# A change to a kernel

A Trainium2 kernel in raw Bass. Each change is traced through the code before it is run; then its result is given, and at the end why.

## The inputs

From the reference program:

~~~python
D_MODEL = 1024
BATCH = 1
SEQ = 1024
DEPTH = 1
N_MIXERS = 4
EPS = 1e-6
LN_EPS = 1e-5
CHUNK = 128
D_FF = 4 * D_MODEL
GM_WIDTH = 2 * D_MODEL
GM_GROUPS = 8
GM_GDIM = GM_WIDTH // GM_GROUPS
S5_WIDTH = D_MODEL
S5_GROUP = 16
S5_GROUPS = S5_WIDTH // S5_GROUP
S5_STATE = 64
S5_DT_MIN = 1e-3
S5_DT_MAX = 1e-1
RET_HEADS = max(4, D_MODEL // 256)
RET_DK = D_MODEL // RET_HEADS
RET_DV = 2 * RET_DK
RET_QD = RET_HEADS * RET_DK
RET_VD = RET_HEADS * RET_DV
ROPE_BASE = 10000.0
SC_WIDTH = D_MODEL
CONV_WIDTH = 3
kernel_name = "interleaved_hybrid_gmlp_s5_retnet_shortconv"
~~~

The reference program's inputs, by name, type and shape:

~~~text
x: float32 [1, 1024, 1024]
norm1_g: float32 [1, 1024]
norm2_g: float32 [1, 1024]
mlp_w1: float32 [1, 1024, 4096]
mlp_w2: float32 [1, 4096, 1024]
final_g: float32 [1024]
a_w_in: float32 [1, 1024, 4096]
a_ln_g: float32 [1, 2048]
a_ws: float32 [1, 8, 128, 128]
a_bs: float32 [1, 8, 128]
a_w_out: float32 [1, 2048, 1024]
b_w_in: float32 [0, 1024, 1024]
b_log_dt: float32 [0, 64]
b_a_re: float32 [0, 64, 64]
b_a_im: float32 [0, 64, 64]
b_b_re: float32 [0, 64, 64, 16]
b_b_im: float32 [0, 64, 64, 16]
b_c_re: float32 [0, 64, 16, 64]
b_c_im: float32 [0, 64, 16, 64]
b_d: float32 [0, 1024]
b_w_glu: float32 [0, 1024, 2048]
c_w_in: float32 [0, 1024, 6144]
c_gn_g: float32 [0, 2048]
c_w_out: float32 [0, 2048, 1024]
d_w_in: float32 [0, 1024, 3072]
d_conv_w: float32 [0, 3, 1, 1024]
d_w_out: float32 [0, 1024, 1024]
~~~

## The kernel

This version passes the check below. Parts that the changes do not touch are left out, as marked.

~~~python
from contextlib import ExitStack
import concourse.bass as bass
from concourse import mybir
F32 = mybir.dt.float32
F32R = mybir.dt.float32r
ALU = mybir.AluOpType
ACT = mybir.ActivationFunctionType
P = 128
T = 1024
D = 1024
W = 2 * D
F = 4 * D
GROUPS = 8
NB = 512
MT = T // P
KT = D // P
JT = W // P
BANKS = 8
QT = NB // P
# ... lines 20 to 24 left out
S_SINGLE = ["a11", "a12", "s2", "s1", "s3", "s4", "a22"]
S_DOUBLE = ["a11", "s1", "s2", "s4", "s3", "a12", "a22"]
COMBOS = ["a12", "s2", "s1", "s3", "s4", "a22"]
STEPPED = {0: ["a11", "a12", "s2", "s1"], 4: ["a11", "a12", "s2", "s1", "s3", "s4", "a22"]}
REGIONS = ["a11", "a12", "a22", "s2", "s3", "s4", "s1"]
# ... lines 30 to 67 left out
def trunk(nc, x, norm1_g, norm2_g, mlp_w1, mlp_w2, final_g, a_w_in, a_ln_g, a_ws, a_bs, a_w_out, out):
# ... lines 69 to 75 left out
    with ExitStack() as ctx:
        def at(name, shape, offset, dt=F32):
            return nc.alloc_sbuf_tensor_at(name, shape, dt, offset=offset)
        def sem(name):
            return ctx.enter_context(nc.semaphore(name))
        BASE = 4224
        REGION = 16384
        HALF = 8192
# ... lines 84 to 86 left out
        v0_at = ring_at + 2 * HALF
        small_at = v0_at + HALF
        def region(name):
            return BASE + REGION * REGIONS.index(name)
        high = {s: at(f"{s}_high", [P, QT, NB], region(s), F32R) for s in REGIONS}
        low = {s: at(f"{s}_low", [P, QT, NB], region(s) + HALF, F32R) for s in REGIONS}
        raw_a11 = at("raw_a11", [P, QT, NB], region("s3"))
        raw_a21 = at("raw_a21", [P, QT, NB], region("s3") + HALF)
        raw_s3 = at("raw_s3", [P, QT, NB], region("s3") + HALF)
        raw_a12 = at("raw_a12", [P, QT, NB], region("s4"))
        raw_s2 = at("raw_s2", [P, QT, NB], region("s4") + HALF)
        raw_s4 = at("raw_s4", [P, QT, NB], region("s4") + HALF)
        raw_s1 = at("raw_s1", [P, QT, NB], region("s1") + HALF)
        raw_a22 = at("raw_a22", [P, QT, NB], region("a22") + HALF)
        raw_of = {"a12": raw_a12, "s2": raw_s2, "s1": raw_s1, "s3": raw_s3, "s4": raw_s4, "a22": raw_a22}
        quad_a11 = at("quad_a11", [P, 4 * QT, P], region("a11"))
        quad_a21 = at("quad_a21", [P, 4 * QT, P], region("a22") + HALF)
        quad_a12 = at("quad_a12", [P, 4 * QT, P], region("s2"))
        quad_a22 = at("quad_a22", [P, 4 * QT, P], region("s1"))
        junk = at("junk", [P, 4, NB], region("s1"))
        junk_low = at("junk_low", [P, 4, NB], region("a22"))
        memory = at("left_and_right", [P, (r_at - BASE) // 2048, NB], BASE)
        def view(offset, blocks):
            first = (offset - BASE) // 2048
            return memory[:, first:first + blocks, :]
        quarter = [view(q_at + HALF * i, QT) for i in range(4)]
        pair_b11 = view(region("s2"), 2 * QT)
        pair_b12 = view(region("s3"), 2 * QT)
        pair_b22 = view(region("s4"), 2 * QT)
        pair_t2 = view(region("s1"), 2 * QT)
        left3 = view(region("a22"), QT)
        rows = at("rows", [P, MT, D], r_at)
        block_of = {"c11": rows[:, 0:4, 0:NB], "c12": rows[:, 0:4, NB:], "c21": rows[:, 4:8, 0:NB],
                    "c22": rows[:, 4:8, NB:]}
        ring_high = [at(f"ring_high{e}", [P, NB], ring_at + 4096 * e, F32R) for e in range(4)]
        ring_low = [at(f"ring_low{e}", [P, NB], ring_at + 4096 * e + 2048, F32R) for e in range(4)]
        pair_at = [ring_at, ring_at + HALF, region("a12"), region("a12") + HALF, region("s4")]
        pair_high = [at(f"pair_high{e}", [P, 2, NB], pair_at[e], F32R) for e in range(5)]
# ... lines 125 to 131 stand in the diff
        scratch = at("scratch", [P, 3, NB], small_at + HALF)
        tiny_at = [small_at + HALF + 6144]
        def tiny(name, shape):
            size = 4
            for s in shape[1:]:
                size *= s
            t = at(name, shape, tiny_at[0])
            tiny_at[0] += (size + 31) // 32 * 32
            return t
        ident = tiny("ident", [P, P])
        gains = tiny("gains", [P, KT + JT])
        g2_fours = tiny("g2_fours", [P, 2, QT])
        neg_g2 = tiny("neg_g2", [P, 2, QT])
        g1, ln_g = gains[:, 0:KT], gains[:, KT:]
        table_load = tiny("table_load", [P, 1])
        eps = tiny("eps", [P, 1])
        neg_g1 = tiny("neg_g1", [P, KT])
        x_sq = tiny("x_sq", [P, 2, MT])
        x_ms = tiny("x_ms", [P, MT])
        x_rms = tiny("x_rms", [P, MT])
        x_rstd = tiny("x_rstd", [P, MT])
        ln_mv = tiny("ln_mv", [P, MT, 2])
        ln_ve = tiny("ln_ve", [P, MT])
        ln_std = tiny("ln_std", [P, MT])
# ... lines 156 to 158 left out
        def later(name, shape):
# ... lines 160 to 162 left out
            t = at(name, shape, sums_at[0])
# ... lines 164 to 176 left out
        ps = ctx.enter_context(nc.psum_tensor("banks", [P, BANKS, NB], F32))
# ... lines 178 to 187 left out
            return v_dram[n, BLOCKS.index(blk)].rearrange("p (k s) -> p k s", s=NB)
        def y_of(blk):
            return y_dram[BLOCKS.index(blk)].rearrange("(k p) s -> p k s", p=P)
        def y_quadrant(blk, q):
            return y_dram[BLOCKS.index(blk)].rearrange("(t r) (q c) -> q r t c", r=32, q=4)[q]
        def weight(n, b):
            kb, fb = int(b[1]) - 1, int(b[2]) - 1
            if n < 4:
                c = (W + D * n if n < 2 else D * (n - 2)) + NB * fb
                return w_in_v[:, 4 * kb:4 * kb + 4, c:c + NB]
            kb = 1 - kb
            c = D * (n - 4) + NB * fb
            return w1_fours[:, kb, :, c:c + NB]
        def weight_double(d, h, b):
            kb, fb = int(b[1]) - 1, int(b[2]) - 1
            source, first = (w_out_v, 8 * h) if d == 0 else (w2_v, 16 * (d - 1) + 8 * h)
            return source[:, first + 4 * kb:first + 4 * kb + 4, NB * fb:NB * (fb + 1)]
        def summed_of(d, h):
            return (2, 4, 6)[d] + h
        x_landed = {b: sem(f"x_landed_{b}") for b in ("a11_first", "a11_second", "a11_right", "a12", "a21", "a22")}
        quarter_landed = [sem(f"quarter_landed{i}") for i in range(4)]
        pair_landed = {(b, h): sem(f"pair_landed_{b}_{h}") for b in ("b11", "b12", "b22") for h in range(2)}
        left3_landed = sem("left3_landed")
        rows_landed = {b: sem(f"rows_landed_{b}") for b in BLOCKS}
# ... lines 212 to 217 stand in the diff
        g2_landed = sem("g2_landed")
        quads_landed = {b: sem(f"quads_landed_{b}") for b in ("a11", "a21", "a12", "a22")}
        pool_quads_landed = {b: sem(f"pool_quads_landed_{b}") for b in ("a21", "a12", "a22")}
        y_turned = sem("y_turned")
        y_scaled = sem("y_scaled")
        g2_negated = sem("g2_negated")
        v_stored = {b: sem(f"v_stored_{b}") for b in BLOCKS}
        y_stored = {b: sem(f"y_stored_{b}") for b in BLOCKS}
        sum_stored = {s: sem(f"sum_stored_{s}") for s in REGIONS}
        out_stored = sem("out_stored")
        last_stored = sem("last_stored")
        unit_begun = sem("unit_begun")
        full = [sem(f"full{b}") for b in range(BANKS)]
        drained = [sem(f"drained{b}") for b in range(BANKS)]
# ... lines 232 to 238 stand in the diff
        t_made = {t: sem(f"t_made_{t}") for t in ("t1", "t2", "t3", "t4")}
        relued = sem("relued")
        p5_added = sem("p5_added")
        acted = sem("acted")
        normed = sem("normed")
        gated = sem("gated")
        s_summed = sem("s_summed")
        ident_zero = sem("ident_zero")
        ident_done = sem("ident_done")
        ws_turned = sem("ws_turned")
        ws_masked = sem("ws_masked")
        gains_negated = sem("gains_negated")
        x_squared = sem("x_squared")
        squares_cleared = sem("squares_cleared")
        eps_set = sem("eps_set")
        first_landed = sem("first_landed")
        second_landed = sem("second_landed")
        x_summed = sem("x_summed")
        x_rooted = sem("x_rooted")
        x_inverted = sem("x_inverted")
        scales_stored = sem("scales_stored")
        scales_landed = sem("scales_landed")
        u_scaled = sem("u_scaled")
        c21_acted = sem("c21_acted")
# ... lines 263 to 312 left out
        def result(bank):
            return ps[:, bank, :].rearrange("p (i h) -> p h i", h=2)
        def filled(eng, what, bank):
            eng.wait_ge(full[bank], fill[what, bank] + 1)
        def emptied(eng, what, bank):
            eng.wait_ge(drained[bank], fill[what, bank] + 1)
# ... lines 319 to 321 left out
        def combo_count(n, s, k=3):
            before = ["a11"] + COMBOS
# ... lines 324 to 335 left out
        def _(pe):
            def begin_fill(what, bank):
                fill[what, bank] = fills[bank]
                if fills[bank]:
                    pe.wait_ge(drained[bank], fills[bank])
                fills[bank] += 1
            def products(bank, stat_high, stat_low, mov_high, mov_low, start, stop, begins):
                mov_high, mov_low = walked(mov_high), walked(mov_low)
                first = nc.tensor.matmul(ps[:, bank, :], stat_high, mov_high, start=start, stop=False,
# ... lines 345 to 347 left out
                nc.tensor.matmul(ps[:, bank, :], stat_high, mov_low, start=False, stop=False, skip_group_check=True)
                last = nc.tensor.matmul(ps[:, bank, :], stat_low, mov_high, start=False, stop=stop,
                                        skip_group_check=True)
                if stop:
                    last.then_inc(full[bank], 1)
            def single_unit(n, pos, k):
                s = S_SINGLE[pos]
                if n in (0, 4):
                    if s in STEPPED[n]:
                        pe.wait_ge(combo_low, combo_count(n, s, k))
                    elif k == 0:
                        pe.wait_ge(combo_low, combo_count(n, s))
                pe.wait_ge(low_done, unit(n, pos, k) + 1)
                e = k % 4
                for m in range(4):
                    bank = set_of(slot(n, pos))[m]
                    if k == 0:
                        begin_fill(("product", n, pos), bank)
                    c = slice(m * P, (m + 1) * P)
                    starts = pos in CHAIN_START or (pos == 5 and kind(n) == "u")
                    start, stop = k == 0 and starts, k == 3
                    if kind(n) == "v":
                        products(bank, high[s][:, k, c], low[s][:, k, c], ring_high[e][:, :], ring_low[e][:, :],
                                 start, stop, m == 0)
                    else:
                        products(bank, ring_high[e][:, c], ring_low[e][:, c], high[s][:, k, :], low[s][:, k, :],
                                 start, stop, m == 0)
# ... lines 375 to 383 stand in the diff
                                          stop=False, skip_group_check=True)
                    if m == 0:
                        mm.then_inc(unit_begun, 1)
                first_turn(1)
                pe.wait_ge(combo_low, 1)
                for m in range(4):
                    c = slice(m * P, (m + 1) * P)
                    nc.tensor.matmul(ps[:, banks[m], :], rows_low[:, c], walked(ring_high[0][:, :]), start=False,
                                     stop=False, skip_group_check=True)
                pe.wait_ge(low_done, unit(0, 0, 0) + 1)
                for m in range(4):
                    c = slice(m * P, (m + 1) * P)
                    nc.tensor.matmul(ps[:, banks[m], :], rows_high[:, c], walked(ring_low[0][:, :]), start=False,
                                     stop=False, skip_group_check=True)
            def double_unit(d, pos, k):
                pe.wait_ge(low_done, unit_double(d, pos, k) + 1)
                e = (k + 2) % 4
                left, right = (0, 1) if left_first(d, pos, k) else (1, 0)
                for m in range(4):
                    bank = set_of(slot_double(d, pos))[m]
                    if k == 0:
                        begin_fill(("double", d, pos), bank)
                    c = slice(m * P, (m + 1) * P)
                    products(bank, pair_high[e][:, left, c], pair_low[e][:, left, c],
                             pair_high[e][:, right, :], pair_low[e][:, right, :],
                             k == 0 and pos in CHAIN_START_DOUBLE, k == 7, m == 0)
            def last_units():
                for m in range(4):
                    bank = set_of(slot_double(2, 6))[m]
                    c = slice(m * P, (m + 1) * P)
                    for k in range(4, 8):
                        if m == 0:
                            pe.wait_ge(low_done, unit_double(2, 6, k) + 1)
                        e = pair_entry(2, 6, k)
                        left, right = (0, 1) if left_first(2, 6, k) else (1, 0)
                        products(bank, pair_high[e][:, left, c], pair_low[e][:, left, c],
                                 pair_high[e][:, right, :], pair_low[e][:, right, :], False, k == 7, m == 0)
            def mini(n, blk):
                held = rows[:, 4:8, 0:NB] if blk == "c12" else spare
                banks = chain_set(n) if blk == "c21" else other_set(n)
                fb = int(blk[2]) - 1
                pe.wait_ge(normed, norm_count(n, blk, 3))
                for m in range(4):
                    begin_fill(("mini", n, blk), banks[m])
                    g = 4 * (n - 2) + 2 * fb + m // 2
                    for c in range(4):
                        mm = nc.tensor.matmul(ps[:, banks[m], c * P:(c + 1) * P], held[:, c, m * P:(m + 1) * P],
                                              ws_t[:, g, :], start=True, stop=True)
# ... lines 432 to 448 stand in the diff
                pe.wait_ge(x_landed[blk], 16)
                for k in range(4):
                    begin_fill(("turn", 0, blk), banks[k])
                    f = (4 * kb + k) * P
                    for c in range(4):
                        tr = nc.tensor.transpose(ps[:, banks[k], c * P:(c + 1) * P],
                                                 rows[:, 4 * tb + c, f:f + P], ident[:, :])
                    tr.then_inc(full[banks[k]], 1)
            def single(n):
                for pos in range(7):
                    for k in range(4):
                        if n == 0 and pos == 0 and k == 0:
                            first_unit()
                        else:
                            single_unit(n, pos, k)
                        if n == 0 and pos == 0 and k == 0:
                            first_turn(2)
                            first_turn(3)
                        if n == 0 and pos == 0 and k > 0:
                            turn({1: "a12", 2: "a21", 3: "a22"}[k], set_of(1))
                        if pos == 4 and k == 1 and kind(n) == "u":
                            if n == 2:
                                pe.wait_ge(ws_masked, 1)
                            mini(n, "c11")
                        if pos == 0 and k == 2 and n == 3:
                            mini(2, "c21")
                        if pos == 6 and k == 1 and kind(n) == "u":
                            mini(n, "c22")
                if kind(n) == "u":
                    mini(n, "c12")
            def double(d):
                for pos in range(7):
                    for k in range(4 if (d, pos) == (2, 6) else 8):
# ... lines 482 to 493 stand in the diff
            for n in range(4, 8):
                single(n)
            double(1)
            double(2)
            last_units()
        @block.sync
        def _(sp):
            counts = {}
            def load(key, dst, src, signal, name):
                counts[name] = counts.get(name, 0) + 16
                landed[key] = (signal, counts[name])
                sp.dma_start(dst, src).then_inc(signal, 16)
            def load_weight(n, b):
                i = places(n)["b11" if b == "b21 again" else b]
                load((b, n), quarter[i][:, :, :], weight(n, b[0:3]), quarter_landed[i], f"quarter{i}")
            def load_sum(t, b):
                i = places(4)[b]
                sp.wait_ge(t_made[t], 32)
                load((t, 4), quarter[i][:, :, :], t_of(t), quarter_landed[i], f"quarter{i}")
            pair_place = {"b11": pair_b11, "b12": pair_b12, "b22": pair_b22, "b21": pair_b11}
            pair_sem = {"b11": "b11", "b12": "b12", "b22": "b22", "b21": "b11"}
            def load_pair(d, b):
                for h in range(2):
                    load((b, d, h), pair_place[b][:, 4 * h:4 * h + 4, :], weight_double(d, h, b),
# ... lines 518 to 528 left out
            def left_freed(d, half):
# ... lines 530 to 535 left out
                elif half == 2:
                    n = 3 if d == 0 else 7
                    filled(sp, ("product", n, 6), set_of(slot(n, 6))[3])
# ... lines 539 to 551 left out
            def store_block(n, blk):
# ... lines 553 to 555 left out
                else:
                    store_sum(n, {"c11": "a11", "c22": "a22", "c12": "a12"}[blk], block_of[blk])
# ... lines 558 to 575 left out
            def single(n):
# ... lines 577 to 604 left out
                if n in (3, 7):
                    filled(sp, ("product", n, 2), set_of(slot(n, 2))[3])
# ... lines 607 to 618 left out
                if kind(n) == "u":
                    for bank in other_set(n):
                        filled(sp, ("mini", n, "c11"), bank)
# ... lines 622 to 631 left out
                else:
# ... lines 633 to 635 left out
                    filled(sp, ("product", n, 4), set_of(slot(n, 4))[3])
# ... lines 637 to 644 left out
                else:
                    filled(sp, ("product", n, 5), set_of(slot(n, 5))[3])
# ... lines 647 to 649 left out
                if kind(n) == "u":
                    for bank in other_set(n):
                        filled(sp, ("mini", n, "c22"), bank)
# ... lines 653 to 661 left out
            def double(d):
# ... lines 663 to 665 left out
                if d < 2:
# ... lines 667 to 673 left out
                    sp.wait_ge(sum_stored["a11"], last)
# ... lines 675 to 681 left out
                    if d == 0:
                        for bank in chain_set(3):
                            filled(sp, ("mini", 3, "c21"), bank)
# ... lines 685 to 739 left out
                if d == 0:
                    load_quads("a11", "c12", quad_a11)
# ... lines 742 to 783 left out
            load_x("a21", 4, 0, NB)
            load_weight(0, "b21")
            load_x("a22", 4, NB, NB)
            load_weight(0, "b12")
            sp.wait_ge(*landed["b21", 0])
            load_weight(0, "b22")
            for q in range(4):
                sp.dma_start(ws_quads[32 * q:32 * q + 32, :, :], ws_v[:, :, 32 * q:32 * q + 32]).then_inc(ws_landed, 16)
            sp.dma_start(bias[:, :, :].rearrange("p g t -> p (g t)"),
                         a_bs.rearrange("a g t -> a (g t)").to_broadcast([P, GROUPS * P])).then_inc(bias_landed, 16)
            sp.dma_start(g2_fours[:, :, :], norm2_g.rearrange("a (h p j) -> p (a h) j", h=2, j=4)).then_inc(g2_landed, 16)
            for n in range(4):
                single(n)
            double(0)
            for n in range(4, 8):
                single(n)
            double(1)
            double(2)
            for m in range(7):
                sp.wait_ge(o_done, m + 1)
                sp.wait_ge(o_done_b, m + 1)
                sp.dma_start(out_v[:, m], rows[:, m]).then_inc(out_stored, 16)
            sp.wait_ge(o_done, MT)
            sp.dma_start(out_v[:, 7, 0:NB], rows[:, 7, 0:NB]).then_inc(out_stored, 16)
            sp.wait_ge(last_stored, 16)
# ... lines 809 to 816 stand in the diff
                elif pos in (0, 1, 5):
                    act.wait_ge(*landed[["b11", "b21", "", "", "", "b22"][pos], n])
                else:
                    act.wait_ge(t_summed, t_sum(n, {2: 1, 3: 0, 4: 2, 6: 3}[pos]))
            def right_place(n, pos):
                return quarter[places(n)[(RIGHT_PLACE_SUMS if n == 4 else RIGHT_PLACE)[pos]]]
            def split_high(n, pos, k):
                if pos == 7:
                    n, pos = n + 1, 0
                u = unit(n, pos, k)
                if u == 0:
                    act.wait_ge(first_landed, 16)
                elif u == 1:
                    act.wait_ge(second_landed, 16)
                else:
                    right_ready(n, pos)
                if n == 4 and pos == 0 and k < 2:
                    act.wait_ge(unit_begun, done(unit_double(0, 6, 6)))
                elif n == 4 and pos == 0:
                    filled(act, ("double", 0, 6), set_of(slot_double(0, 6))[3])
                elif u >= 4 and k < 3:
                    act.wait_ge(unit_begun, done(u - 4))
                elif u >= 4:
                    before = (n, pos - 1) if pos else (n - 1, 6)
                    filled(act, ("product", *before), set_of(slot(*before))[3])
                nc.scalar.activation(ring_high[k][:, :], right_place(n, pos)[:, k, :], ACT.Copy)\
                  .then_inc(high_done, 1)
            def split_pair_high(d, pos, k):
# ... lines 845 to 857 left out
                if d < 2 and j < 2:
                    filled(act, ("product", last, 1), set_of(slot(last, 1))[3])
                elif d < 2 and j == 2:
                    act.wait_ge(unit_begun, done(u - 5))
                elif d < 2 and j == 3:
                    filled(act, ("product", last, 6), set_of(slot(last, 6))[3])
# ... lines 864 to 867 left out
                else:
                    before = (d, pos - 1) if pos else (d - 1, 6)
                    filled(act, ("double", *before), set_of(slot_double(*before))[3])
# ... lines 871 to 877 left out
            def evict_turned(blk, banks, steps=range(4)):
                dst = {"a11": raw_a11, "a12": raw_a12, "a21": raw_a21, "a22": raw_a22}[blk]
                kb = int(blk[2]) - 1
                for k in steps:
                    f = 4 * kb + k
                    filled(act, ("turn", 0, blk), banks[k])
                    if blk == "a11":
                        act.wait_ge(combo_low, k + 1)
                    nc.scalar.activation(dst[:, k, :], ps[:, banks[k], :], ACT.Copy, scale=g1[:, f:f + 1])\
                      .then_inc(drained[banks[k]], 1)
            def first_high(k):
                filled(act, ("turn", 0, "a11"), 4 + k)
                nc.scalar.activation(high["a11"][:, k, :], ps[:, 4 + k, :], ACT.Copy, scale=g1[:, k:k + 1])\
# ... lines 891 to 897 left out
            def high_a11():
                for k in range(4):
                    act.wait_ge(y_scaled, k + 1)
                    nc.scalar.activation(high["a11"][:, k, :], raw_a11[:, k, :], ACT.Copy).then_inc(combo_high, 1)
            def high_turned(s, steps=range(4)):
                if s == "a12":
                    act.wait_ge(unit_begun, done(unit_double(0, 6, 5)))
                for k in steps:
                    act.wait_ge(y_turned, {"a12": 8, "a22": 12}[s] + k + 1)
                    nc.scalar.activation(high[s][:, k, :], raw_of[s][:, k, :], ACT.Copy,
                                         scale=g2_fours[:, 0, k:k + 1]).then_inc(combo_high, 1)
            def high_step(n, s, k):
                act.wait_ge(combo_sum, combo_sum_count(n, s, k))
                nc.scalar.activation(high[s][:, k, :], raw_of[s][:, k, :], ACT.Copy).then_inc(combo_high, 1)
            def high_combo(n, s):
# ... lines 913 to 917 left out
                nc.scalar.activation(high[s][:, :, :], raw_of[s][:, :, :], ACT.Copy).then_inc(combo_high, 1)
            def snap(n, i, rows_of=range(4)):
# ... lines 920 to 926 left out
                elif n > 2:
                    act.wait_ge(s_summed, s_sum(n - 1, 0))
                    act.wait_ge(sum_stored[["a11", "s4", "s2"][i]], stored(["a11", "s4", "s2"][i], n - 1))
                for m in rows_of:
                    filled(act, ("product", n, pos), banks[m])
                    nc.scalar.activation(halves(block_of[blk][:, m, :]), result(banks[m]), ACT.Copy,
                                         scale=-1.0 if n >= 4 and blk == "c12" else 1.0)\
                      .then_inc(drained[banks[m]], 1)
            def finished(n, blk, m):
                pos = {"c11": 1, "c22": 4, "c12": 5, "c21": 6}[blk]
                bank = set_of(slot(n, pos))[m]
                if blk == "c21":
                    filled(act, ("product", n, pos), bank)
# ... lines 940 to 942 left out
            def activate(n, blk):
# ... lines 944 to 952 left out
                if kind(n) == "v":
                    act.wait_ge(x_inverted, 1)
                    for m in range(4):
                        src = finished(n, blk, m)
                        t = 4 * (int(blk[1]) - 1) + m
                        nc.scalar.activation(halves(block_of[blk][:, m, :]), src, ACT.Gelu_apprx_tanh, scale=x_rstd[:, t:t + 1])\
                          .then_inc(drained[banks[m]] if blk == "c21" else acted, 1)
# ... lines 960 to 969 left out
                for m in range(4):
                    src = finished(n, blk, m)
                    nc.scalar.activation(halves(block_of[blk][:, m, :]), src, ACT.Relu)\
                      .then_inc(drained[banks[m]] if blk == "c21" else relued, 1)
# ... lines 974 to 997 left out
            def high_a12(k):
                emptied(act, ("turn", 0, "a12"), set_of(1)[k])
                nc.scalar.activation(high["a12"][:, k, :], raw_a12[:, k, :], ACT.Copy).then_inc(combo_high, 1)
# ... lines 1001 to 1142 left out
            def double(d):
                for pos in range(7):
# ... lines 1145 to 1148 left out
                    if pos == 5 and d == 2:
                        nc.scalar.activation(table_load[:, :], ident[:, 0:1], ACT.Sqrt)
# ... lines 1151 to 1184 left out
            nc.scalar.activation(table_load[:, :], ident[:, 0:1], ACT.Sqrt)
# ... lines 1186 to 1204 left out
            emptied(act, "g1", 7)
# ... lines 1206 to 1209 left out
            evict_turned("a11", set_of(1), (0, 1))
# ... lines 1211 to 1235 left out
        def _(dve):
            def raw_rows(k):
                nc.vector.tensor_scalar(raw_a11[:, k, :], ps[:, 4 + k, :], g1[:, k:k + 1], None, ALU.mult)\
                  .then_inc(drained[4 + k], 1)
            def s3_rows(k):
                filled(dve, ("turn", 0, "a21"), 4 + k)
                emptied(dve, ("turn", 0, "a11"), 4 + k)
                dve.wait_ge(gains_negated, 1)
                nc.vector.scalar_tensor_tensor(out=raw_s3[:, k, :], in0=ps[:, 4 + k, :], scalar=neg_g1[:, k:k + 1],
                                               in1=raw_a11[:, k, :], op0=ALU.mult, op1=ALU.add)\
                  .then_inc(drained[4 + k], 1)
            def scale_u(n, blk):
# ... lines 1248 to 1251 left out
                nc.vector.tensor_tensor(block_of[blk], block_of[blk],
                                        scale_b[:, half:half + 1, :].to_broadcast([P, QT, NB]), ALU.mult)\
                  .then_inc(u_scaled, 1)
            def scale_c21(n):
                for bank in other_set(n):
                    filled(dve, ("mini", n, "c12"), bank)
                for m in range(4):
                    bank = chain_set(n)[m]
                    filled(dve, ("product", n, 6), bank)
                    nc.vector.tensor_tensor(halves(block_of["c21"][:, m, :]), result(bank), halves(scale_b[:, 1, :]),
                                            ALU.mult)\
                      .then_inc(drained[bank], 1)
# ... lines 1264 to 1296 left out
                    args = q["b12"], q["b22"], q["b12"]
                else:
                    dve.wait_ge(*landed["b21 again", n])
                    dve.wait_ge(low_done, unit(n, 2, 3) + 1)
                    args = q["b21"], q["b11"], q["b21"]
                nc.vector.tensor_tensor(*args, ALU.subtract if n < 4 else ALU.add).then_inc(t_summed, 1)
            def sum_t_double(d, i, h):
                c = slice(4 * h, 4 * h + 4)
                if i == 0:
                    dve.wait_ge(*landed["b11", d, h])
                    dve.wait_ge(*landed["b12", d, h])
                    dve.wait_ge(low_done, unit_double(d, 0, 4 * h + 3) + 1)
                    args = pair_b11[:, c], pair_b12[:, c], pair_b11[:, c]
                elif i == 1:
                    dve.wait_ge(*landed["b22", d, h])
                    dve.wait_ge(t_summed, t_sum_double(d, h))
                    args = pair_t2[:, c], pair_b22[:, c], pair_b11[:, c]
                elif i == 2:
                    dve.wait_ge(t_summed, t_sum_double(d, h))
                    args = pair_b12[:, c], pair_b22[:, c], pair_b12[:, c]
                else:
                    dve.wait_ge(*landed["b21", d, h])
                    dve.wait_ge(low_done, unit_double(d, 2, 4 * h + 3) + 1)
                    args = pair_t2[:, c], pair_b11[:, c], pair_t2[:, c]
# ... lines 1321 to 1327 stand in the diff
                                               in1=high["a11"][:, k, :].bitcast(F32), op0=ALU.mult, op1=ALU.subtract)\
                  .then_inc(combo_low, 1)
            def low_a11(n, k):
                dve.wait_ge(combo_high, high_count(n, "a11", k))
                nc.vector.tensor_tensor(low["a11"][:, k, :], raw_a11[:, k, :], high["a11"][:, k, :].bitcast(F32),
                                        ALU.subtract).then_inc(combo_low, 1)
            def low_turned(s, steps=range(4)):
                for k in steps:
                    dve.wait_ge(combo_high, high_count(4, s, k))
                    nc.vector.scalar_tensor_tensor(out=low[s][:, k, :], in0=raw_of[s][:, k, :],
                                                   scalar=g2_fours[:, 0, k:k + 1],
                                                   in1=high[s][:, k, :].bitcast(F32), op0=ALU.mult, op1=ALU.subtract)\
                      .then_inc(combo_low, 1)
            def low_step(n, s, k):
                dve.wait_ge(combo_high, high_count(n, s, k))
                nc.vector.tensor_tensor(low[s][:, k, :], raw_of[s][:, k, :], high[s][:, k, :].bitcast(F32),
                                        ALU.subtract).then_inc(combo_low, 1)
            def low_combo(n, s):
                dve.wait_ge(combo_high, high_count(n, s))
                nc.vector.tensor_tensor(low[s][:, :, :], raw_of[s][:, :, :], high[s][:, :, :].bitcast(F32),
                                        ALU.subtract).then_inc(combo_low, 1)
            def turn_y(blk, steps=range(4)):
                src, dst = {"a11": (quad_a11, raw_a11), "a21": (quad_a21, raw_a21), "a12": (quad_a12, raw_a12),
                            "a22": (quad_a22, raw_a22)}[blk]
                dve.wait_ge(quads_landed[blk], 64 if blk == "a11" else 128)
                if blk != "a11":
# ... lines 1354 to 1370 left out
            def sum_turned(s, steps=range(4)):
                for k in steps:
# ... lines 1373 to 1384 left out
                    nc.vector.scalar_tensor_tensor(out=out[:, k, :], in0=left[:, k, :], scalar=gain[:, k:k + 1],
                                                   in1=right[:, k, :], op0=ALU.mult, op1=op).then_inc(combo_sum, 1)
            def add_block(n, blk, steps=range(4)):
# ... lines 1388 to 1391 left out
                for m in steps:
                    bank = set_of(slot(n, pos))[m]
                    emptied(dve, ("product", n, kept), set_of(slot(n, kept))[m])
                    filled(dve, ("product", n, pos), bank)
                    piece = halves(block_of[blk][:, m, :])
                    if n >= 4 and blk == "c22":
                        nc.vector.tensor_tensor(piece, piece, result(bank), ALU.subtract).then_inc(drained[bank], 1)
                    else:
                        nc.vector.tensor_tensor(piece, result(bank), piece, ALU.add).then_inc(drained[bank], 1)
            ADD_TO = ["c11", "c22", "c12", "c12", "c22", "c11", "c21"]
            def add_rows(d, pos, steps=range(4)):
# ... lines 1403 to 1409 left out
                for m in steps:
                    bank = set_of(slot_double(d, pos))[m]
                    filled(dve, ("double", d, pos), bank)
# ... lines 1413 to 1415 left out
                    if d == 0:
                        nc.vector.tensor_tensor(piece, result(bank), piece, ALU.add).then_inc(drained[bank], 1)
                    else:
                        nc.vector.scalar_tensor_tensor(
                            out=piece, in0=result(bank), scalar=y_r2[:, 4 * tb + m:4 * tb + m + 1], in1=piece,
                            op0=ALU.mult, op1=ALU.add).then_inc(drained[bank], 1)
# ... lines 1422 to 1430 left out
            def gate_sum(n, blk, m):
# ... lines 1432 to 1435 left out
                filled(dve, ("mini", n, blk), banks[m])
# ... lines 1437 to 1439 left out
                nc.vector.scalar_tensor_tensor(
                    out=scratch[:, j % 3, :].rearrange("p (c t) -> p c t", t=P),
                    in0=ps[:, banks[m], :].rearrange("p (c t) -> p c t", t=P), scalar=ln_g[:, f:f + 1],
                    in1=bias[:, g:g + 1, :].to_broadcast([P, QT, P]), op0=ALU.mult, op1=ALU.add)\
                  .then_inc(drained[banks[m]], 1)
            def gate_product(n, blk, m):
# ... lines 1446 to 1452 left out
                nc.vector.tensor_tensor(block_of[blk][:, m, :], scratch[:, j % 3, :], block_of[blk][:, m, :],
                                        ALU.mult).then_inc(gated, 1)
# ... lines 1455 to 1584 left out
            def single(n):
# ... lines 1586 to 1613 left out
                if n == 2:
# ... lines 1615 to 1623 left out
                    nc.vector.scalar_tensor_tensor(out=ln_shift[:, :], in0=ln_mv[:, :, 0], scalar=-1.0,
                                                   in1=ln_rstd[:, :], op0=ALU.mult, op1=ALU.mult).then_inc(ln_step, 1)
# ... lines 1626 to 1635 left out
                if n == 1:
                    dve.wait_ge(g2_landed, 16)
                    nc.vector.tensor_scalar(neg_g2[:, :, :], g2_fours[:, :, :], -1.0, None, ALU.mult)\
# ... lines 1639 to 1726 left out
            def double(d):
# ... lines 1728 to 1765 left out
                for pos in range(1, 7):
                    if d == 1 and pos == 1:
                        dve.wait_ge(y_squared, 16)
                        nc.vector.tensor_scalar(y_ms_a[:, :], y_sq[:, 1, :], 1.0 / D, EPS, ALU.mult, ALU.add)\
                          .then_inc(y_step, 1)
                        dve.wait_ge(y_step, 1)
                        nc.vector.scalar_tensor_tensor(out=y_ms[:, :], in0=y_sq[:, 0, :], scalar=1.0 / D,
                                                       in1=y_ms_a[:, :], op0=ALU.mult, op1=ALU.add).then_inc(y_step, 1)
# ... lines 1774 to 1784 left out
                    for k in range(4, 8):
# ... lines 1786 to 1791 left out
                        if d == 0 and pos == 5 and k < 7:
                            turn_y("a11", [k - 3])
# ... lines 1794 to 1801 left out
                        if d == 2 and pos == 6 and k == 5:
                            dve.wait_ge(o_squared, 8)
                            nc.vector.tensor_scalar(o_ms_a[:, :], o_sq[:, 1, :], 1.0 / D, EPS, ALU.mult, ALU.add)\
# ... lines 1805 to 1809 left out
                    for k in range(4):
# ... lines 1811 to 1817 left out
                        if pos < 6 or d == 1:
                            split_pair_low(d, pos + 1, k)
                            if (d, pos, k) == (0, 1, 1):
                                sum_s(3, 2)
                            if (d, pos, k) == (0, 1, 2):
                                sum_s(3, 3)
                            if (d, pos, k) == (0, 4, 2):
                                turn_y("a11", [0])
                            if (d, pos, k) == (0, 5, 0):
                                low_a11(4, 0)
                                low_a11(4, 1)
                            if (d, pos, k) == (0, 5, 1):
                                turn_y("a21", [1])
                        elif d == 0:
                            split_low(3, 7, k)
            def finish_first():
                dve.wait_ge(o_squared, 12)
                dve.wait_ge(o_step, 1)
                nc.vector.scalar_tensor_tensor(out=o_ms[:, :], in0=o_sq[:, 0, 0:4], scalar=1.0 / D,
                                               in1=o_ms_a[:, 0:4], op0=ALU.mult, op1=ALU.add).then_inc(o_step, 1)
                dve.wait_ge(o_rooted, 1)
                nc.vector.reciprocal(o_rstd[:, 0:4], o_rms[:, 0:4]).then_inc(o_step, 1)
                dve.wait_ge(o_step, 3)
                finish_a(0)
# ... lines 1842 to 1856 stand in the diff
            first_low(3)
            raw_rows(2)
            raw_rows(3)
            split_low(0, 0, 2)
            split_low(0, 0, 3)
            for n in range(4):
                single(n)
            double(0)
            for n in range(4, 8):
                single(n)
            double(1)
            double(2)
            finish_a(1)
            finish_a(2)
            add_rows(2, 6, [0])
            finish_a(3)
            for i, m in enumerate((4, 5, 6, 7)):
                dve.wait_ge(o_rooted, m - 2)
                nc.vector.reciprocal(o_rstd[:, m:m + 1], o_rms[:, m:m + 1]).then_inc(o_step, 1)
                dve.wait_ge(o_step, m)
                if i == 2:
                    add_rows(2, 6, [3])
                finish_a(m)
                if i < 2:
                    add_rows(2, 6, [i + 1])
        @block.gpsimd
        def _(pool):
            nc.gpsimd.memset(ident[:, :], 0.0).then_inc(ident_zero, 1)
            pool.wait_ge(ident_zero, 1)
            nc.gpsimd.affine_select(out=ident[:, :], in_=ident[:, :], compare_op=ALU.not_equal, fill=1.0,
# ... lines 1887 to 1916 left out
            for m in range(MT):
                pool.wait_ge(o_squared, m + 1)
                nc.gpsimd.tensor_tensor(rows[:, m, NB:], rows[:, m, NB:], final_b[:, NB:], ALU.mult)\
                  .then_inc(o_multiplied, 1)
_INS = ["x", "norm1_g", "norm2_g", "mlp_w1", "mlp_w2", "final_g", "a_w_in", "a_ln_g", "a_ws", "a_bs", "a_w_out"]
# ... lines 1922 to 1936 left out
~~~

## The check

Each version is built for the chip and then run in the instruction-level simulator with its race detector on. The run must end, and the outputs must be finite and agree with the reference within bounds. A version can fail by a data race, a semaphore race, a deadlock, NaN or inf, wrong values, a read of memory that it has not written, or a refusal by the build. The simulator fills memory that was never written with NaN and refuses most reads of bytes that still belong to an earlier tile. The race detector takes semaphore waits and drains, with what follows from them, as order. Queue order serves between TensorE's matmuls and transposes, except in the row-tile case below; on another engine it does not order a compute instruction's write after an earlier compute instruction's read, whatever the distance. It also counts as data races, when nothing orders them, two engines on one PSUM bank and 32-partition quadrant, reads included; two matmuls from different row tiles of one tiling mode into one bank and quadrant; and two Pool instructions in which different Q7 cores both read or both write the same 16 partitions, the cores being counted from each operand's start partition. A wait on an engine's compute instruction covers its earlier compute instructions. Most reads of SBUF or PSUM bytes last written under another tensor's name are refused, padding included.

## Change 1, to the kernel above

~~~diff
--- before.py
+++ after.py
@@ -125,7 +125,8 @@
         pair_low = [at(f"pair_low{e}", [P, 2, NB], pair_at[e] + 4096, F32R) for e in range(5)]
         spare = at("spare", [P, QT, NB], v0_at)
         ws_quads = at("ws_quads", [P, 4 * GROUPS, 32], v0_at)
-        gain_rows = at("gain_rows", [KT + JT, P], v0_at + 4096)
+        g1_rows = at("g1_rows", [KT, P], v0_at + 4096)
+        gain_rows = at("gain_rows", [JT, P], v0_at + 4096 + 4 * P)
         ws_t = at("ws_t", [P, GROUPS, P], small_at)
         final_b = at("final_b", [P, D], small_at)
         bias = at("bias", [P, GROUPS, P], small_at + 4096)
@@ -212,6 +213,7 @@
         spare_landed = sem("spare_landed")
         v12_landed = sem("v12_landed")
         g1_landed = sem("g1_landed")
+        gains_landed = sem("gains_landed")
         ws_landed = sem("ws_landed")
         bias_landed = sem("bias_landed")
         final_landed = sem("final_landed")
@@ -232,7 +234,9 @@
         high_done = sem("high_done")
         low_done = sem("low_done")
         combo_high = sem("combo_high")
+        first_turned = sem("first_turned")
         first_rounded = sem("first_rounded")
+        filler_set = sem("filler_set")
         combo_low = sem("combo_low")
         combo_sum = sem("combo_sum")
         t_summed = sem("t_summed")
@@ -375,9 +379,9 @@
             def first_unit():
                 banks = set_of(slot(0, 0))
                 rows_high, rows_low = high["a11"][:, 0, :], low["a11"][:, 0, :]
-                pe.wait_ge(first_rounded, 1)
                 pe.wait_ge(high_done, unit(0, 0, 0) + 1)
                 for m in range(4):
+                    pe.wait_ge(first_rounded, 1 + m // 2)
                     begin_fill(("product", 0, 0), banks[m])
                     c = slice(m * P, (m + 1) * P)
                     mm = nc.tensor.matmul(ps[:, banks[m], :], rows_high[:, c], walked(ring_high[0][:, :]), start=True,
@@ -432,17 +436,23 @@
                     mm.then_inc(full[banks[m]], 1)
             def warm(count):
                 for _ in range(count):
-                    nc.tensor.matmul(ps[:, 0, 0:P], ident[:, :], ident[:, :], start=True, stop=True)
+                    nc.tensor.matmul(ps[:, 0, 0:P], scratch[:, 0, 0:P], scratch[:, 0, 0:P], start=True, stop=True)
             def turn_g1():
-                pe.wait_ge(g1_landed, 32)
+                pe.wait_ge(g1_landed, 16)
                 begin_fill("g1", 7)
-                nc.tensor.transpose(ps[:, 7, 0:KT + JT], gain_rows[:, :], ident[0:KT + JT, 0:KT + JT]).then_inc(full[7], 1)
+                nc.tensor.transpose(ps[:, 7, 0:KT], g1_rows[:, :], ident[0:KT, 0:KT]).then_inc(full[7], 1)
+            def turn_gains():
+                pe.wait_ge(gains_landed, 16)
+                begin_fill("gains", 6)
+                nc.tensor.transpose(ps[:, 6, 0:JT], gain_rows[:, :], ident[0:JT, 0:JT]).then_inc(full[6], 1)
             def first_turn(k):
                 pe.wait_ge(x_landed[["a11_first", "a11_second", "a11_right", "a11_right"][k]], 16)
                 begin_fill(("turn", 0, "a11"), 4 + k)
                 for c in range(4):
                     tr = nc.tensor.transpose(ps[:, 4 + k, c * P:(c + 1) * P], rows[:, c, k * P:(k + 1) * P],
                                              ident[:, :])
+                    if (k, c) == (0, 1):
+                        tr.then_inc(first_turned, 1)
                 tr.then_inc(full[4 + k], 1)
             def turn(blk, banks):
                 tb, kb = int(blk[1]) - 1, int(blk[2]) - 1
@@ -482,12 +492,14 @@
                         double_unit(d, pos, k)
                         if d == 0 and pos == 0 and k == 3:
                             mini(3, "c21")
+            pe.wait_ge(filler_set, 1)
+            warm(3)
             pe.wait_ge(ident_done, 1)
+            turn_g1()
             warm(2)
-            turn_g1()
+            first_turn(0)
+            turn_gains()
             warm(1)
-            first_turn(0)
-            warm(3)
             for n in range(4):
                 single(n)
             double(0)
@@ -809,8 +821,8 @@
             sp.wait_ge(out_stored, 16 * MT)
         @block.scalar
         def _(act):
-            act.dma_start(gain_rows[0:KT, :], norm1_g.rearrange("a (k p) -> (a k) p", p=P)).then_inc(g1_landed, 16)
-            act.dma_start(gain_rows[KT:KT + JT, :], a_ln_g.rearrange("a (k p) -> (a k) p", p=P)).then_inc(g1_landed, 16)
+            act.dma_start(g1_rows[:, :], norm1_g.rearrange("a (k p) -> (a k) p", p=P)).then_inc(g1_landed, 16)
+            act.dma_start(gain_rows[:, :], a_ln_g.rearrange("a (k p) -> (a k) p", p=P)).then_inc(gains_landed, 16)
             def right_ready(n, pos):
                 if n == 4 and pos in SUM_OF:
                     act.wait_ge(*landed[SUM_OF[pos], 4])
@@ -1321,7 +1333,7 @@
                 nc.vector.tensor_tensor(*args, ALU.subtract).then_inc(t_summed, 1)
             def first_low(k):
                 if k == 0:
-                    dve.wait_ge(first_rounded, 1)
+                    dve.wait_ge(first_rounded, 2)
                 else:
                     dve.wait_ge(combo_high, k)
                 nc.vector.scalar_tensor_tensor(out=low["a11"][:, k, :], in0=ps[:, 4 + k, :], scalar=g1[:, k:k + 1],
@@ -1842,15 +1854,21 @@
             def finish_a(m):
                 nc.vector.scalar_tensor_tensor(out=rows[:, m, 0:NB], in0=rows[:, m, 0:NB], scalar=o_rstd[:, m:m + 1],
                                                in1=final_b[:, 0:NB], op0=ALU.mult, op1=ALU.mult).then_inc(o_done, 1)
+            nc.vector.memset(scratch[:, 0, 0:P], 0.0).then_inc(filler_set, 1)
             filled(dve, "g1", 7)
             nc.vector.tensor_scalar(neg_g1[:, :], ps[:, 7, 0:KT], -1.0, None, ALU.mult).then_inc(gains_negated, 1)
-            nc.vector.tensor_copy(gains[:, :], ps[:, 7, 0:KT + JT]).then_inc(drained[7], 1)
+            nc.vector.tensor_copy(gains[:, 0:KT], ps[:, 7, 0:KT]).then_inc(drained[7], 1)
             emptied(dve, "g1", 7)
+            dve.wait_ge(first_turned, 1)
+            nc.vector.tensor_scalar(high["a11"][:, 0, 0:2 * P], ps[:, 4, 0:2 * P], g1[:, 0:1], None, ALU.mult)\
+              .then_inc(first_rounded, 1)
             filled(dve, ("turn", 0, "a11"), 4)
-            nc.vector.tensor_scalar(high["a11"][:, 0, :], ps[:, 4, :], g1[:, 0:1], None, ALU.mult)\
+            nc.vector.tensor_scalar(high["a11"][:, 0, 2 * P:], ps[:, 4, 2 * P:], g1[:, 0:1], None, ALU.mult)\
               .then_inc(first_rounded, 1)
             first_low(0)
             split_low(0, 0, 0)
+            filled(dve, "gains", 6)
+            nc.vector.tensor_copy(gains[:, KT:], ps[:, 6, 0:JT]).then_inc(drained[6], 1)
             first_low(1)
             split_low(0, 0, 1)
             first_low(2)
~~~

### Trace

1. The diff, in order.
- Tensors: `gain_rows` `[24, P]` is split into `g1_rows` `[8, P]` at v0_at+4096 and `gain_rows` `[16, P]` at v0_at+4608.
- Semaphores: `gains_landed`, `first_turned` and `filler_set` are added.
- `first_unit`: the single wait on `first_rounded` ≥ 1 becomes a wait on `1 + m // 2` inside the loop over m.
- `warm` reads `scratch[:, 0, 0:P]` instead of `ident`, and still writes bank 0.
- `turn_g1` waits for 16 and transposes 8 rows into bank 7. `turn_gains` transposes 16 rows into bank 6.
- `first_turn`: the transpose with (k, c) == (0, 1) increments `first_turned`.
- PE start order becomes filler wait, warm(3), ident wait, turn_g1, warm(2), first_turn(0), turn_gains, warm(1).
- ACT: the two gain DMAs now signal separate semaphores.
- `first_low(0)` waits for `first_rounded` ≥ 2.
- DVE start: a memset of `scratch`, a `gains` copy in two parts, and the first rounding in two halves of bank 4. The first half is gated by `first_turned`.

2. Layout. `ws_quads` is 32 × 32 × 4 = 4096 bytes per partition, so it ends at v0_at+4096. `g1_rows` takes 512 bytes, up to v0_at+4608, and `4 * P` is 512, so `gain_rows` starts exactly there and ends at v0_at+5120. The old tensor ended at v0_at+4608. `spare` spans HALF = 8192 bytes from v0_at, so it already overlaid this area and covers the extra 512 bytes as well. Its use as `held` in the minis of n ≥ 2 comes long after PE has read the gain rows. The two rows tensors are each written by one DMA under their own name.

3. DMA signals. Each semaphore receives one DMA of 16 and is waited for at 16. The old wait was 32 on a shared semaphore, which was two full completions. Nothing partial can satisfy either new wait.

4. Filler. `nc.vector.memset(scratch[:, 0, 0:P], 0.0).then_inc(filler_set, 1)` is the first DVE instruction printed. PE waits `filler_set` ≥ 1 before `warm(3)`, so the operand is written under the name `scratch` and finite. A later writer of the same bytes is `gate_sum`, which waits `filled(dve, ("mini", n, blk), banks[m])`. That is a matmul far behind all warm matmuls, and MATMULs complete in program order, so the overwrite is ordered. The warm matmuls write bank 0 with start=True and later real fills also start there on the same engine in queue order. No reader of bank 0 is printed before the first product.

5. Gain transposes. `ident[0:8, 0:8]` matches `g1_rows` with 8 partitions, and `ident[0:16, 0:16]` matches 16. Both follow the `ident_done` wait. The outputs `[P, 8]` and `[P, 16]` fp32 fit one bank. DVE copies `gains[:, 0:KT]` from bank 7, then `emptied(dve, "g1", 7)` orders the later scalar reads of `g1`.

6. Does the additional fill of bank 6 upset counts or block? `begin_fill("gains", 6)` finds fills[6] = 0, so no wait, and full[6] becomes 1. Next, `first_turn(2)` finds fills[6] = 1 and waits drained[6] ≥ 1. That comes from the `gains[:, KT:]` copy, which DVE issues after `split_low(0, 0, 0)`. PE reaches `first_turn(2)` after `first_unit`, whose own waits are combo_low ≥ 1 (first_low(0)) and low_done ≥ 1 (split_low(0,0,0)). Both precede the copy on DVE and depend on nothing after it. `filled` and `emptied` take their values from `fill`, so later bank 6 users shift by one with it: fill[("turn",0,"a11"),6] = 1 and `raw_rows(2)` brings drained[6] to 2. No cycle shows.

7. Rounding waits in `first_unit`. For m = 0 and 1 PE waits first_rounded ≥ 1 and reads columns 0:128 and 128:256 of `high["a11"][:, 0]`, inside the half 0:256 written by the first `tensor_scalar`. For m = 2 and 3 it waits for 2 and reads 256:512, the second half. Only DVE increments the semaphore, both times on compute instructions, and completion of the later one covers the earlier, so value 1 means the first half. `first_low(0)` reads all 512 columns after value 2. The high half being written while PE reads the other one is disjoint SBUF, which is no overlap.

8. Bank 4 during `first_turn(0)`. Its four transposes write `ps[:, 4, c * P:(c + 1) * P]` for c = 0, 1, 2, 3, columns 0:128 up to 384:512, on all 128 partitions. The c = 1 transpose increments `first_turned` to 1. PE has no wait between it and c = 2 or c = 3; the next thing is full[4] on c = 3.
DVE does `dve.wait_ge(first_turned, 1)` and then reads `ps[:, 4, 0:2 * P]`. The bytes it reads, columns 0:256, are complete: c = 0 precedes c = 1 and the wait covers both.
Is the read ordered against c = 2 and c = 3? Its only predecessors from PE are c = 0 and c = 1. The full[4] wait, `filled(dve, ("turn", 0, "a11"), 4)`, now sits after this read. In the other direction, PE issues c = 2 without waiting for anything from DVE. The read and the two writes are therefore unordered.
The columns are disjoint, but 4 × 128 fp32 = 2 KiB is exactly one bank, and both sides touch all four quadrants. The Trainium skill's PSUM page says that a TensorE write and a VectorE read in one bank and 32-partition quadrant collide even at disjoint columns, with no arbitration, and that guarding must go by bank × quadrant. The check counts that as a data race.

9. Could another wait close it? DVE's earlier waits are on full[7] and drained[7], both before first_turn(0) in PE order. `x_landed` gates only the start of the transposes, and the wait for `first_turned` is what releases DVE while c = 2 is next on PE. Nothing separates them.

10. Remaining places. The second `tensor_scalar` of bank 4 follows full[4], so all transposes are done; `turn_gains` writes bank 6 and `warm(1)` bank 0 meanwhile, away from bank 4. The second read and `first_low(0)` come before `drained[4]`; a bank 4 refill waits for that count. ACT's handling of bank 5 and above at start, partly in left-out lines, is untouched by the diff. The semaphores `first_turned` and `filler_set` each have a single increment.

11. Weighing. Layout, counts, operand shapes and the deadlock question closed. What stays is the split read: DVE on bank 4 under `first_turned` against transposes c = 2 and c = 3 of the same bank, unordered on every schedule and met at the very start of the kernel. The values would likely be right in the simulator, so the forecast is a reported PSUM bank race before any output is compared.

Verdict before the run: it fails with a data race (chance of passing: 4 in 100).

### Result

The version failed with a data race.

~~~text
PsumBankConflict: PSUM bank conflict (core 0): DVE READ(banks) and the earlier PE WRITE(banks) both use PSUM bank 4, partitions 0-31, and nothing orders them: the earlier instruction is PE instruction #10 and engine DVE is only synchronized with PE instructions through #8.
Prior Instruction I-148 :  PE Matmult out=[dt.float32@banks_set+2432:[[4096, 128], [1, 128]]] in=[dt.float32@ident_105_set:[[128, 128], [1, 128]], dt.float32@rows_78_set+3072:[[8192, 128], [1, 128]]] start_tensor_calc=True stop_tensor_calc=True is_transpose=True tile_size=(128, 128) tile_position=(0, 0)  update:S[full4]++1
Current Instruction I-8655 : DVE TensorScalarPtr wait:S[first_turned]>=1 out=[dt.float32r@a11_high_49_set:[[2048, 128], [1, 256]]] in=[dt.float32@banks_set+2048:[[4096, 128], [1, 256]], dt.float32@gains_106_set:[[24, 128], [1, 1]]] op0=AluOpType.mult reverse0=False op1=AluOpType.bypass reverse1=False apply_transpose=False is_tensor_scalar_addr=False is_scalar_tensor_tensor=False is_tensor_tensor_scan=False negate_second_output=False  update:S[first_rounded]++1
~~~

## Trying a fix

Step 8 found it. PE #10 is the c = 3 transpose (`update:S[full4]++1`, offset 2432); DVE, synchronized only through #8 (c = 1) by `first_turned`, reads bank 4. The repair tried here puts the first half's read after `full[4]`, which leaves `first_turned` useless; the split rounding stays.

~~~diff
--- before.py
+++ after.py
@@ -235,5 +235,4 @@
         low_done = sem("low_done")
         combo_high = sem("combo_high")
-        first_turned = sem("first_turned")
         first_rounded = sem("first_rounded")
         filler_set = sem("filler_set")
@@ -452,6 +451,4 @@
                     tr = nc.tensor.transpose(ps[:, 4 + k, c * P:(c + 1) * P], rows[:, c, k * P:(k + 1) * P],
                                              ident[:, :])
-                    if (k, c) == (0, 1):
-                        tr.then_inc(first_turned, 1)
                 tr.then_inc(full[4 + k], 1)
             def turn(blk, banks):
@@ -1860,8 +1857,7 @@
             nc.vector.tensor_copy(gains[:, 0:KT], ps[:, 7, 0:KT]).then_inc(drained[7], 1)
             emptied(dve, "g1", 7)
-            dve.wait_ge(first_turned, 1)
+            filled(dve, ("turn", 0, "a11"), 4)
             nc.vector.tensor_scalar(high["a11"][:, 0, 0:2 * P], ps[:, 4, 0:2 * P], g1[:, 0:1], None, ALU.mult)\
               .then_inc(first_rounded, 1)
-            filled(dve, ("turn", 0, "a11"), 4)
             nc.vector.tensor_scalar(high["a11"][:, 0, 2 * P:], ps[:, 4, 2 * P:], g1[:, 0:1], None, ALU.mult)\
               .then_inc(first_rounded, 1)
~~~

The wait on `full[4]` covers all four transposes, so no PE write of bank 4 is left unordered with either half's read. PE reaches that increment without needing either rounding, so no cycle arises. Counts of `first_rounded`, `full` and `drained` stay as they were. The remaining risk is a fault that the early stop hid, likely in a left-out user of `scratch`, of `first_rounded` or of the bytes under `gain_rows`; that weighs little. Chance of passing: 87 in 100.

The patched version passed the check.

The run confirms that the wait on `full[4]`, now ahead of both roundings, cures the fault; the patched version was not run on a chip. It adds no more order than bank 4 needs. It gives up the read of the first half during transposes c = 2 and c = 3, and `first_turned` with it. The two-step `first_rounded` and the rest of the change stay. The left-out users that the forecast names were a guess, labelled likely; the run shows no fault there.

## Why change 1 failed

The deciding rule is order by bank × 32-partition quadrant, disjoint columns included. It stands in the check and in the Trainium skill's PSUM page. Before the change, `filled(dve, ("turn", 0, "a11"), 4)` stood ahead of the only rounding of bank 4, and its increment sits on the last transpose.

On a chip, the skill says that such a TensorE write and VectorE read overlapping in time raise `PSUM_COLLISION`, with wrong data likely for the reader. Whether these short streams overlap each time was not run.

The trace in hindsight. The verdict was right, and step 8 decided it. Step 9 rightly found no other wait, but it places `drained[7]` in PE order; DVE's own copy of the gains raises that count, and it orders no transpose of bank 4 either.

One statement is incomplete. Step 6 gives the waits of `first_unit` as `combo_low` and `low_done`, but the printed code also waits there for `high_done`, for `first_rounded` and, through `first_turn(1)`, for `x_landed`. The `first_rounded` increments precede the `gains[:, KT:]` copy on DVE, and the passing run shows no deadlock with that copy in place, so the conclusion stands.

Step 10's claim that the reads come before `drained[4]` is borne out by the printed `evict_turned("a11", set_of(1), (0, 1))` on ACT, which waits for `combo_low` ≥ 1, so for `first_low(0)`, before it drains its first bank, likely bank 4, since `set_of` is left out. Step 6 takes the unit numbers and the ACT start from left-out code.

The patched version keeps the split gain tensors, the filler, the additional fill of bank 6, the late `gains[:, KT:]` copy and the rounding in two halves with its stepped waits. Its pass shows, in the simulator, that these bring no fault that the check reports.

To carry over. When a consumer is released before a group of PSUM writes has ended, check which bank and quadrants the remaining writes use: within one bank and 32-partition quadrant, disjoint columns do not make accesses of two engines safe together unless something orders them.
